# Transformer forward pass with mixed attention, convolution and gated feed-forward layers

A Trainium2 kernel in Tile, and a series of changes to it. Each change is traced through the code, then its result is given.

`block1` runs two layers of `ffn1`, `mixer1` and `ffn1` over the residual `xs`, and further layers with modulation and a context stream follow. `load_w` brings weights by DMA into `wraw`; ScalarE copies them to `hi` and VectorE writes the remainder to `lo`, with three slots for each of the three. TensorE accumulates products of these pairs in PSUM pools that are opened per stage beside the two slots of `tp`, and ScalarE or VectorE evicts them. Between weight groups, `tick` advances the generators in `side`, which prepare the modulation of the later layers. The framework derives the waits from the tiles that each instruction reads and writes, a tile takes its slot at its first write, and `after` adds order between the accumulation groups of one bank.

## The inputs

The reference program's inputs, by name, type and shape:

~~~text
x: float32 [1, 256, 1024]
positions: int32 [1, 256]
ffn1_norm: float32 [2, 1024]
ffn1_gate: float32 [2, 1024, 2816]
ffn1_up: float32 [2, 1024, 2816]
ffn1_down: float32 [2, 2816, 1024]
mix_norm: float32 [2, 1024]
w_in: float32 [2, 1024, 2304]
pool_w: float32 [2, 4, 64, 64]
pool_scale: float32 [2, 256]
conv_w: float32 [2, 31, 256]
conv_b: float32 [2, 256]
conv_ln_g: float32 [2, 256]
conv_ln_b: float32 [2, 256]
w_out: float32 [2, 1024, 1024]
ffn2_norm: float32 [2, 1024]
ffn2_gate: float32 [2, 1024, 2816]
ffn2_up: float32 [2, 1024, 2816]
ffn2_down: float32 [2, 2816, 1024]
final_norm: float32 [1024]
c_2: float32 [1, 1024]
ctx_2: float32 [1, 256, 1024]
c_ctx_2: float32 [1024]
w_ada_2: float32 [2, 1024, 6144]
b_ada_2: float32 [2, 6144]
norm_g_2: float32 [2, 4, 1024]
w_in_ab_2: float32 [1, 1024, 2560]
a_w_s_2: float32 [1, 4, 128, 128]
a_b_s_2: float32 [1, 4, 128]
a_v_g_2: float32 [1, 512]
b_rpb_2: float32 [1, 8, 15, 31]
w_out_ab_2: float32 [1, 1024, 1024]
w_qkv_c_2: float32 [1, 1024, 1536]
c_q_g_2: float32 [1, 64]
c_k_g_2: float32 [1, 64]
w_out_c_2: float32 [1, 1024, 1024]
w_up_2: float32 [2, 1024, 5632]
conv_w_2: float32 [2, 3, 5632]
conv_b_2: float32 [2, 5632]
w_down_2: float32 [2, 2816, 1024]
~~~

## The kernel

This version passes the check below. Parts that the changes do not touch are left out, as marked.

~~~python
import math
from contextlib import ExitStack
import numpy as np
import concourse.bass as bass
import concourse.tile as tile
from concourse import mybir
F32 = mybir.dt.float32
F32R = mybir.dt.float32r
I32 = mybir.dt.int32
AF = mybir.ActivationFunctionType
ALU = mybir.AluOpType
AX = mybir.AxisListType
PSUM = bass.MemoryType.PSUM
NOSYNC = mybir.DependencyInfo(mybir.DependencyClass.NoSync, mybir.DependencyReason.DATA)
D, DFF, S = 1024, 2816, 256
KD, KF = D // 128, DFF // 128
NEG = -1e30
NMM, NSP, NPY = 2, 3, 1
NHOLD = 2
HK, KM = 1, 1
KN = 20
EM = 6
RA, RB = 0.45, 2.4
SCALE = 0.125
RSQRT = (0.27405939, -4.24202642, 5.26542766, -0.903489949, 1.70681203)
TWO_PI = 2.0 * math.pi
def _const_tables():
    col = {}
    parts = []
    def put(name, arr):
        arr = np.asarray(arr, np.float32).reshape(128, -1)
        o = sum(p.shape[1] for p in parts)
        col[name] = (o, o + arr.shape[1])
        parts.append(arr)
# ... lines 35 to 38 left out
    dm = np.where(cnt > 0, np.log(np.maximum(cnt, 1).astype(np.float64)), NEG)
    for name, m in (("causal", cm), ("dil", dm)):
        put(name, np.concatenate([m[:128, :128], m[128:, :256]], axis=1))
    wnd = np.array([[2, 4], [8, 16]])
# ... lines 43 to 54 left out
def _rpb_index():
    q, k = np.arange(256)[:, None], np.arange(256)[None, :]
    r, qc, kr, kc = q // 64, q % 64, k // 64, k % 64
    c0 = np.clip(qc - 8, 0, 48)
    inside = (kc >= c0) & (kc < c0 + 16)
    idx = (kr - r + 7) * 31 + (kc - qc + 15)
    return np.where(inside, idx, 15 * 31)
def _cols(v):
    v = np.asarray(v)
    return np.ascontiguousarray(v.reshape(-1, 128).T)
def _fm(w, n0, n1):
    w = np.asarray(w)[:, n0:n1]
    return w.reshape(-1, 128, (n1 - n0) // 256, 256).transpose(2, 1, 0, 3)
def _tm(w, n0, n1, width=512):
    w = np.asarray(w)[:, n0:n1]
    return w.reshape(-1, 128, (n1 - n0) // width, width).transpose(2, 1, 0, 3)
_QKV = ((256, 768), (1024, 1536), (768, 1024), (1536, 1792))
# ... lines 72 to 93 left out
    def put(name, arr):
        o = sum(p.shape[1] for p in parts)
        col[name] = (o, o + arr.shape[1])
        parts.append(arr)
# ... lines 98 to 108 left out
_PLAIN = ["final_norm", "w_ada_2", "b_ada_2", "norm_g_2", "a_b_s_2", "c_q_g_2", "c_k_g_2"]
def build(tc, a, out, col, ccol, stop=99):
    nc = tc.nc
    V, A, P, T = nc.vector, nc.scalar, nc.gpsimd, nc.tensor
    with ExitStack() as ctx:
        _build(ctx, tc, nc, V, A, P, T, a, out, col, ccol, stop)
def _build(ctx, tc, nc, V, A, P, T, a, out, col, ccol, stop):
    def pool(name, bufs, space=None, stack=None, side=None):
        kw = dict(space=space) if space is not None else {}
        if side is not None:
            kw["side"] = side
        return (stack or ctx).enter_context(tc.tile_pool(name=name, bufs=bufs, reuse_waits="tile", **kw))
    const = pool("const", 1)
    wraw = pool("wraw", 3)
    whi = pool("whi", 3)
    wlo = pool("wlo", 3)
    res = pool("res", 1)
    small = pool("small", 3)
    pn = pool("pn", 2)
    tp = pool("tp", 2, PSUM)
    xs = res.tile([128, 2, D], F32, name="xs")
    xc = res.tile([128, 2, D], F32, name="xc")
    cst = const.tile([128, a["consts"].shape[1]], F32, name="cst")
    par = const.tile([128, a["params"].shape[1]], F32, name="par")
# ... lines 133 to 138 left out
    junk = res.tile([128, 512], F32, name="junk")
    xT = [res.tile([128, KD, 512], F32R, name=n) for n in ("xTh", "xTl")]
    def C(name):
        lo, hi = ccol[name]
        return cst[:, lo:hi]
    def pcol(name, i):
        lo, _ = col[name]
        return par[:, lo + i:lo + i + 1]
# ... lines 147 to 150 left out
    def load_w(src, split=2):
        srcs = src if isinstance(src, list) else [src]
        k, n = sum(x.shape[1] for x in srcs), srcs[0].shape[2]
        raw = wraw.tile([128, 2048], F32, name="raw")[:, :k * n].rearrange("p (k n) -> p k n", n=n)
        k0 = 0
        for x in srcs:
            nc.sync.dma_start(raw[:, k0:k0 + x.shape[1]], x)
            k0 += x.shape[1]
        hi = whi.tile([128, 2048], F32R, name="hi")[:, :k * n].rearrange("p (k n) -> p k n", n=n)
        lo = wlo.tile([128, 2048], F32R, name="lo")[:, :k * n].rearrange("p (k n) -> p k n", n=n)
        step = -(-k // split)
        behind = hold.pop(0) if hold else ()
        for k0 in range(0, k, step):
            s = slice(k0, min(k, k0 + step))
            f = A.activation(hi[:, s], raw[:, s], AF.Copy)
            e = V.tensor_tensor(lo[:, s], raw[:, s], hi[:, s].bitcast(F32), op=ALU.subtract)
            for x, y in zip((f, e), behind):
                after(x, y)
        last_lo[:] = [e]
        return hi, lo
# ... lines 171 to 177 left out
    def after(first, last):
        tc.add_manual_dep(first.ins, last.ins.name, NOSYNC, reason="groups of one bank in turn")
    def split(hi, lo, src, scale=None):
        return (A.activation(hi, src, AF.Copy),
                V.tensor_tensor(lo, src, hi.bitcast(F32), op=ALU.subtract))
    def rsqrt(v, n, root=1.0):
        y, t, u, w = (small.tile([128, n], F32, name=f"rs{i}", tag=f"rs{i}_{n}") for i in range(4))
# ... lines 185 to 196 left out
    def rstd(ssum, n, count, eps):
        v = small.tile([128, n], F32, name="rv", tag=f"rv{n}")
        V.tensor_scalar(v, ssum, count * eps, None, op0=ALU.add)
        return rsqrt(v, n, math.sqrt(count))
    def sumsq(tts):
        ss = small.tile([128, 4, 2], F32, name="ss")
        for tt in tts:
            for h in range(2):
                A.activation(junk, xs[:, tt, h * 512:(h + 1) * 512], AF.Square,
                             accum_out=ss[:, tt, h:h + 1])
        return ss
    def rms_cols(ss, t0, nt):
        v = small.tile([128, nt], F32, name="ssv", tag=f"ssv{nt}")
        V.scalar_tensor_tensor(v, ss[:, t0:t0 + nt, 0], D * 1e-6, ss[:, t0:t0 + nt, 1],
                               op0=ALU.add, op1=ALU.add)
        return rsqrt(v, nt, math.sqrt(D))
    class Norm1:
        def __init__(self, gname, l):
            self.gain, self.l = gname, l
            self.ss, self.done = None, 0
        def half(self):
            h, self.done = self.done, self.done + 1
            if h == 0:
                self.ss = small.tile([128, 2, 2], F32, name="ssp")
# ... lines 221 to 223 left out
            for k in range(4 * h, 4 * h + 4, 2):
                ps = tp.tile([128, 2, 256], F32, name="xtp", tag="tp")
# ... lines 226 to 235 left out
        def finish(self):
            while self.done < 2:
                self.half()
            r = rms_cols(self.ss, 0, 2)
            pr = tp.tile([128, 256], F32, name="prb", tag="tp")
            for tt in range(2):
                T.matmul(pr[:, tt * 128:(tt + 1) * 128], r[:, tt:tt + 1].to_broadcast([128, 128]), ident,
                         start=True, stop=True)
            rb = pn.tile([128, 256], F32, name="rb", tag="dg")
            A.activation(rb, pr, AF.Copy)
            return r, rb
    def fm_pair(mm, w, mcols, n, name):
        ps = mm.tile([128, 2, n], F32, name=name, tag="mm")
        last = None
        for j in range(2):
            for k in range(KD):
                f, e = mm3(ps[:, j], w, xT, (slice(None), k, slice(j * 128, (j + 1) * 128)),
                           (slice(None), k, slice(0, n)), k == 0, k == KD - 1)
                if k == 0 and last is not None:
                    after(f, last)
            last = e
        return ps
    def ffn1(norm, nxt, wg, wu, wd, l, after_mixer, nside=0, early=None, between=None):
        with ExitStack() as st:
            work = pool("fwork", 2, stack=st, side="right")
            hp = pool("fh", 1, stack=st, side="right")
            banks = [pool(n, b, PSUM, st) for n, b in (("fa", 2), ("fb", 4))]
            turn = iter((banks[:1] * 2 if after_mixer else []) + (banks[1:] * 4 + banks[:1] * 2) * 8)
            side_steps(8)
            r, rb = norm.finish()
            rh = small.tile([128, 2], F32, name="rh")
            V.tensor_scalar(rh, r, 0.5, None, op0=ALU.mult)
            hT = [hp.tile([128, KF, 256], F32R, name=n) for n in ("hTh", "hTl")]
            for m in range(0, KF, 2):
                cg = load_w(wg[m // 2])
                cu = load_w(wu[m // 2])
                if early is not None and m in (0, EM):
                    next(early)
                pg = fm_pair(next(turn), cg, m, 256, "pg")
                pu = fm_pair(next(turn), cu, m, 256, "pu")
                g = work.tile([128, 2, 256], F32, name="g")
                V.tensor_tensor(g, pg, rb[:, None, :].to_broadcast([128, 2, 256]), op=ALU.mult)
                A.activation(g, g, AF.Silu)
                h = work.tile([128, 2, 256], F32, name="h")
                V.tensor_tensor(h, pu, g, op=ALU.mult)
                split(hT[0][:, m:m + 2], hT[1][:, m:m + 2], h)
                tick(nside)
            if between is not None:
                between()
            for half in range(2):
                bank = banks[half == (nxt is None)]
                py = [bank.tile([128, 512], F32, name="py", tag="mm") for _ in range(2)]
                for k0 in range(0, KF, 4):
                    k1 = min(KF, k0 + 4)
                    if nxt and half and k0 == KN:
                        nxt.half()
                    cd = load_w(wd[half][:, k0:k1])
                    ks = [(k, tt) for k in range(k0, k1) for tt in range(2)]
                    if half and k1 == KF:
                        ks.sort(key=lambda x: x[1])
                    for k, tt in ks:
                            mm3(py[tt], hT, cd, (slice(None), k, slice(tt * 128, tt * 128 + 128)),
                                (slice(None), k - k0), k == 0, k == KF - 1)
                    tick(nside)
                for tt in range(2):
                    xv = xs[:, tt, half * 512:(half + 1) * 512]
                    V.scalar_tensor_tensor(xv, py[tt], rh[:, tt:tt + 1], xv, op0=ALU.mult, op1=ALU.add)
    def rope_tables():
        with ExitStack() as st:
            w = pool("rwork", 1, stack=st)
            pi = w.tile([128, 2], I32, name="pi")
            nc.sync.dma_start(pi, a["pos"])
            pf = w.tile([128, 2], F32, name="pf")
            V.tensor_copy(pf, pi)
            ang = w.tile([128, 2, 8], F32, name="ang")
            for tt in range(2):
                V.tensor_scalar(ang[:, tt], C("inv"), pf[:, tt:tt + 1], None, op0=ALU.mult)
            kk = w.tile([128, 2, 8], F32, name="kk")
# ... lines 314 to 329 left out
    def bc_mid(ap, n):
        return ap[:, None, :].to_broadcast([128, n, ap.shape[-1]])
    def mixer1(norm, nxt, l):
        w_fm, w_tm, w_out = a["w_in_fm"][l], a["w_in_tm"][l], a["w_out"][l]
        with ExitStack() as st:
# ... lines 335 to 345 left out
            ga = pn.tile([128, 2, 256], F32, name="ga", tag="xv", bufs=3)
            V.tensor_tensor(ga, pa, rb2, op=ALU.mult)
            gg = pn.tile([128, 2, 256], F32, name="gg", tag="xv", bufs=3)
            V.tensor_tensor(gg, pg, rb2, op=ALU.mult)
            A.activation(gg, gg, AF.Tanh, scale=0.5)
            hc = keep.tile([128, 2, 30 + 256], F32, name="hc")
            P.memset(hc[:, :, 0:30], 0.0)
            V.scalar_tensor_tensor(hc[:, :, 30:], gg, 1.0, ga, op0=ALU.add, op1=ALU.mult)
            qkv = keep.tile([128, 2, 1536], F32, name="qkv")
            def qkv_part(n):
                cw = [load_w(w_tm[n][:, k0:k0 + 4]) for k0 in (0, 4)]
                pq = [mm.tile([128, 512], F32, name="pq", tag="mm") for _ in range(2)]
                for k in range(KD):
                    for tt in range(2):
                        mm3(pq[tt], xT, cw[k // 4], (slice(None), k, slice(tt * 128, tt * 128 + 128)),
                            (slice(None), k % 4), k == 0, k == KD - 1)
                for tt in range(2):
                    A.activation(qkv[:, tt, n * 512:(n + 1) * 512], pq[tt], AF.Copy,
                                 scale=r[:, tt:tt + 1])
            def scores(qo, mask, name):
                v8 = qkv[:, :, qo:qo + 512].rearrange("p t (h d) -> p t h d", d=64)
                t1, t2 = v8[:, :, :, 0:8], v8[:, :, :, 8:16]
                cb, sb = (t[:, :, None, :].to_broadcast([128, 2, 8, 8]) for t in (cs, sn))
                rt = [work.tile([128, 2, 8, 8], F32, name=f"rt{i}", bufs=1) for i in range(4)]
                V.tensor_tensor(rt[0], t1, cb, op=ALU.mult)
                V.tensor_tensor(rt[1], t2, sb, op=ALU.mult)
                V.tensor_tensor(rt[2], t2, cb, op=ALU.mult)
                V.tensor_tensor(rt[3], t1, sb, op=ALU.mult)
                V.tensor_tensor(t1, rt[0], rt[1], op=ALU.subtract)
                V.tensor_tensor(t2, rt[2], rt[3], op=ALU.add)
                qkT = keep.tile([128, 4, 256], F32, name="qkT")
                for tt in range(2):
                    ps = tp.tile([128, 4, 128], F32, name="pqk", tag="tp")
                    for b in range(4):
                        T.transpose(ps[:, b], qkv[:, tt, qo + b * 128:qo + (b + 1) * 128], ident)
                    A.activation(qkT[:, :, tt * 128:(tt + 1) * 128], ps, AF.Copy)
                e0 = work.tile([128, 4, 128], F32, name="e0", bufs=1)
                e1 = work.tile([128, 4, 256], F32, name="e1", bufs=1)
                mx = small.tile([128, 8], F32, name="mx")
                den = small.tile([128, 8], F32, name="den")
                for qt in range(2):
                    nk = 128 + 128 * qt
                    pss = [ta.tile([128, 2, nk], F32, name="ps", tag="ta") for _ in range(2)]
                    for i in range(2):
                        for par in range(2):
                            hs = slice(64 * par, 64 * par + 64)
                            T.matmul(pss[par][:, i], qkT[hs, i, qt * 128:qt * 128 + 128], qkT[hs, 2 + i, 0:nk],
                                     start=True, stop=True)
                    mk = mask[:, 0:128] if qt == 0 else mask[:, 128:384]
                    for par in range(2):
                        e = (e0, e1)[qt][:, 2 * par:2 * par + 2]
                        c0 = 4 * qt + 2 * par
                        mc = slice(c0, c0 + 2)
                        V.scalar_tensor_tensor(e, pss[par], SCALE, bc_mid(mk, 2), op0=ALU.mult, op1=ALU.add)
                        V.reduce_max(mx[:, mc], e, axis=AX.X, negate=True)
                        for i in range(2):
                            A.activation(e[:, i], e[:, i], AF.Exp, bias=mx[:, c0 + i:c0 + i + 1],
                                         accum_out=den[:, c0 + i:c0 + i + 1])
                        V.reciprocal(den[:, mc], den[:, mc])
                        V.tensor_tensor(e, e, den[:, mc, None].to_broadcast([128, 2, nk]), op=ALU.mult)
                pt0 = keep.tile([128, 4, 256], F32, name=f"pt0{name}")
                pt1 = keep.tile([128, 4, 128], F32, name=f"pt1{name}")
                for src, ko, dst in ((e0, 0, pt0[:, :, 0:128]), (e1, 0, pt0[:, :, 128:256]), (e1, 128, pt1)):
                    ps = tp.tile([128, 4, 128], F32, name="ppt", tag="tp")
                    for h in range(4):
                        T.transpose(ps[:, h], src[:, h, ko:ko + 128], ident)
                    A.activation(dst, ps, AF.Copy)
                return pt0, pt1
            def values(pt, vo, m0):
                pt0, pt1 = pt
                for j in range(2):
                    ps = ta.tile([128, 256], F32, name="pyv", tag="ta")
# ... lines 418 to 423 left out
            def pool_mix(pp):
                up = keep.tile([128, 2, 16 + 256], F32, name="up")
                P.memset(up[:, :, 0:16], 0.0)
                V.tensor_tensor(up[:, :, 16:], pp, rb2, op=ALU.mult)
                s2 = work.tile([128, 2, 272], F32, name="s2", bufs=1)
                P.tensor_tensor(s2[:, :, 1:], up[:, :, 1:], up[:, :, :-1], op=ALU.add)
                s4 = work.tile([128, 2, 272], F32, name="s4", bufs=1)
                P.tensor_tensor(s4[:, :, 3:], s2[:, :, 3:], s2[:, :, 1:-2], op=ALU.add)
                s8 = work.tile([128, 272], F32, name="s8", bufs=1)
                P.tensor_tensor(s8[:, 7:], s4[:, 1, 7:], s4[:, 1, 3:-4], op=ALU.add)
                s16 = work.tile([128, 272], F32, name="s16", bufs=1)
                P.tensor_tensor(s16[:, 15:], s8[:, 15:], s8[:, 7:-8], op=ALU.add)
                sums = ((s2[0:64, 0], s4[64:128, 0]), (s8[0:64], s16[64:128]))
                pl = keep.tile([128, 2, 256], F32, name="pl")
                rw, rc = C("pool_rw"), C("pool_rc").rearrange("p (j t) -> p j t", j=2)
                for j in range(2):
                    for s in range(2):
                        hs = slice(64 * s, 64 * s + 64)
                        sv = sums[j][s]
                        e = work.tile([128, 16], F32, name="pe16")
                        P.tensor_tensor(e[hs], sv[:, 16:32], rc[hs, j], op=ALU.mult)
                        P.tensor_tensor(pl[hs, j, 0:16], e[hs], up[hs, j, 16:32], op=ALU.subtract)
                        V.scalar_tensor_tensor(pl[hs, j, 16:], sv[:, 32:], rw[hs, j:j + 1], up[hs, j, 32:],
                                               op0=ALU.mult, op1=ALU.subtract)
                for j in range(2):
                    ps = tp.tile([128, 256], F32, name="pps", tag="tp")
                    for s in range(2):
                        hs = slice(64 * s, 64 * s + 64)
                        T.matmul(ps[hs], poolw[hs, l, j, :], pl[hs, j, :], start=True, stop=True)
                    sc = pcol("pool_scale", l * 2 + j)
                    A.activation(mixT[0][:, j], ps, AF.Copy, scale=sc)
                    V.scalar_tensor_tensor(mixT[1][:, j], ps, sc, mixT[0][:, j].bitcast(F32),
                                           op0=ALU.mult, op1=ALU.subtract)
            def conv_module():
                yc = keep.tile([128, 2, 256], F32, name="yc")
                for t in range(31):
                    pr = work.tile([128, 256], F32, name="pr", bufs=3)
                    A.activation(pr if t else yc[:, 1], hc[:, 1, t:t + 256], AF.Copy,
                                 scale=pcol("conv_w", (l * 31 + t) * 2 + 1))
                    if t:
                        P.tensor_tensor(yc[:, 1], yc[:, 1], pr, op=ALU.add)
                for t in range(31):
                    w = pcol("conv_w", (l * 31 + t) * 2)
                    src = hc[:, 0, t:t + 256]
                    if t == 0:
                        V.tensor_scalar(yc[:, 0], src, w, None, op0=ALU.mult)
                    else:
                        V.scalar_tensor_tensor(yc[:, 0], src, w, yc[:, 0], op0=ALU.mult, op1=ALU.add)
                for j in range(2):
                    A.activation(yc[:, j], yc[:, j], AF.Identity, scale=0.5, bias=pcol("conv_b", l * 2 + j))
                pm = ta.tile([128, 256], F32, name="pm", tag="ta")
                for j in range(2):
                    T.matmul(pm, mean.to_broadcast([128, 128]), yc[:, j], start=j == 0, stop=j == 1)
                for j in range(2):
                    V.tensor_tensor(yc[:, j], yc[:, j], pm, op=ALU.subtract)
                sq = work.tile([128, 2, 272], F32, name="sq", tag="s2", bufs=1)[:, :, :256]
                A.activation(sq, yc, AF.Square)
                pv = tp.tile([128, 2], F32, name="pv", tag="tp")
                for tt in range(2):
                    for j in range(2):
                        T.matmul(pv[:, tt:tt + 1], sq[:, j, tt * 128:tt * 128 + 128], mean,
                                 start=j == 0 and tt == 0, stop=j == 1, skip_group_check=True)
                rl = rstd(pv, 2, 1.0, 1e-5)
                prl = tp.tile([128, 256], F32, name="prl", tag="tp")
                for tt in range(2):
                    T.matmul(prl[:, tt * 128:(tt + 1) * 128], rl[:, tt:tt + 1].to_broadcast([128, 128]),
                             ident, start=True, stop=True)
                for j in range(2):
                    V.tensor_tensor(yc[:, j], yc[:, j], prl, op=ALU.mult)
                    A.activation(yc[:, j], yc[:, j], AF.Identity, scale=pcol("conv_ln_g", l * 2 + j),
                                 bias=pcol("conv_ln_b", l * 2 + j))
                th = work.tile([128, 2, 272], F32, name="th", tag="s4", bufs=1)[:, :, :256]
                A.activation(th, yc, AF.Tanh, scale=0.5)
                V.scalar_tensor_tensor(yc, th, 1.0, yc, op0=ALU.add, op1=ALU.mult)
                A.activation(mixT[0][:, 6:8], yc, AF.Copy, scale=0.5)
                V.scalar_tensor_tensor(mixT[1][:, 6:8], yc, 0.5, mixT[0][:, 6:8].bitcast(F32),
                                       op0=ALU.mult, op1=ALU.subtract)
            qkv_part(0)
            qkv_part(1)
            pt_moba = scores(0, C("causal"), "m")
            pp = fm_pair(mm, load_w(w_fm[2]), 0, 256, "pp")
            pool_mix(pp)
            qkv_part(2)
            pt_dil = scores(512, C("dil"), "d")
            conv_module()
            values(pt_moba, 1024, 2)
            values(pt_dil, 1280, 4)
            po = [[mm.tile([128, 512], F32, name="po", tag="mm") for _ in range(2)] for _ in range(2)]
            for k0 in range(0, KD, 2):
                cw = load_w(w_out[k0 // 2])
                def part(k, half):
                    for tt in range(2):
                        mm3(po[tt][half], mixT, cw, (slice(None), k, slice(tt * 128, tt * 128 + 128)),
                            (slice(None), k - k0, slice(half * 512, half * 512 + 512)), k == 0, k == KD - 1)
                ks = (k0, k0 + 1)
                for k, half in ([(k, h) for k in ks for h in range(2)] if k0 < KD - 2 else
                                [(k, h) for h in range(2) for k in ks]):
                    part(k, half)
                    if k == KD - 1:
# ... lines 523 to 525 left out
                        if half == 0:
                            nxt.half()
    def row_bc(src, n=128):
        return src.rearrange("(o d) -> o d", o=1).to_broadcast([n, src.shape[0]])
    scr = ctx.enter_context(tc.tile_pool(name="scr", bufs=1, space=bass.MemoryType.DRAM))
    sc_c = const.tile([128, 2, KD], F32, name="sc_c")
    ones = const.tile([128, 1], F32, name="ones")
    P.memset(ones, 1.0)
    mean = const.tile([128, 1], F32, name="mean")
    P.memset(mean, 1.0 / 256)
    poolw = const.tile([128, 2, 2, 64], F32, name="poolw")
    cs = const.tile([128, 2, 8], F32, name="cs")
    sn = const.tile([128, 2, 8], F32, name="sn")
    def setup():
        nc.sync.dma_start(par[:, 16:], a["params"][:, 16:])
        for s, n in enumerate(("c_2", "c_ctx_2")):
            lo, hi = col[n]
            A.activation(sc_c[:, s], par[:, lo:hi], AF.Silu)
        yield
        nc.sync.dma_start(cst[:, 128:], a["consts"][:, 128:])
        nc.sync.dma_start(poolw, a["pool_w"])
        nc.sync.dma_start(xc, a["ctx_2"].rearrange("(t p) d -> p t d", p=128))
        rope_tables()
        yield
    mods = [(const.tile([128, 6, KD, 2], F32, name=f"modc{l}"),
             scr.tile([2, 2, 2, 512], F32, name=f"rows{l}")) for l in range(2)]
    aacc = [res.tile([128, 1024], F32, name=f"aacc{s}") for s in range(2)]
    def ada(l, v):
        modc, rows = mods[l]
        ns = 2 if l == 0 or v < 2 else 1
        for k in range(KD):
            if k % 2 == 0:
                raw = wraw.tile([128, 2048], F32, name="raw").rearrange("p (k n) -> p k n", k=2)
# ... lines 559 to 571 left out
        ps = tp.tile([128, 512], F32, name="par_", tag="tp")[:nr]
# ... lines 573 to 577 left out
        br = pn.tile([128, 512], F32, name="abr", tag="xv", bufs=3)[:nr]
# ... lines 579 to 582 left out
        if v % 3 < 2:
            pt = tp.tile([128, 4, 128], F32, name="padt", tag="tp")[:, :, :nr]
# ... lines 585 to 589 left out
        else:
            i = v // 3
            gp = pn.tile([128, 512], F32, name="agp", tag="xv", bufs=3)[:nr]
# ... lines 593 to 599 left out
    def ada_steps(l):
        for v in range(6):
            yield from ada(l, v)
    side = [ada_steps(l) for l in range(2)]
    owed, left = [0.0], [0]
    def side_steps(n):
        owed[0], left[0] = 0.0, n
    def tick(n, l=0):
        owed[0] += n
        while owed[0] >= 1 and left[0] > 0:
            owed[0] -= 1
            left[0] -= 1
            next(side[l], None)
    def block1():
        norms = [Norm1(g, l) for l in range(2) for g in ("ffn1_norm", "mix_norm", "ffn2_norm")] + [None]
        for l in range(2):
            n = norms[3 * l:]
            ffn1(n[0], n[1], a["ffn1_gate"][l], a["ffn1_up"][l], a["ffn1_down"][l], l, False, RA, (setup(), None)[l])
            mixer1(n[1], n[2], l)
            ffn1(n[2], n[3], a["ffn2_gate"][l], a["ffn2_up"][l], a["ffn2_down"][l], l, True, (RA, 0.0)[l],
                 between=(None, even_ctx)[l])
    def final_norm1():
        ss = sumsq((0, 1))
        r = rms_cols(ss, 0, 2)
        for h in range(2):
            hs = slice(512 * h, 512 * h + 512)
            gB = pn.tile([128, 512], F32, name="gB", tag="xv", bufs=3)
            nc.sync.dma_start(gB, row_bc(a["final_norm"][hs]))
            for tt in range(2):
                V.scalar_tensor_tensor(xs[:, tt, hs], xs[:, tt, hs], r[:, tt:tt + 1], gB,
                                       op0=ALU.mult, op1=ALU.mult)
    def X(tt):
        return xs[:, tt] if tt < 2 else xc[:, tt - 2]
    def modulation(l, i, ns):
        modc = mods[l][0]
        t = pn.tile([128, KD, 2], F32, name="acol")
# ... lines 636 to 640 left out
    def squares(tt, dst):
        for h in range(2):
            A.activation(junk, X(tt)[:, h * 512:(h + 1) * 512], AF.Square, accum_out=dst[:, h:h + 1])
    def stats2(s):
        ss = small.tile([128, 2, 2], F32, name="ssp")
        for t in range(2):
            squares(2 * s + t, ss[:, t])
        r = rms_cols(ss, 0, 2)
        dg = pn.tile([128, 2, 128], F32, name="dg")
        for t in range(2):
            V.tensor_scalar(dg[:, t], ident, r[:, t:t + 1], None, op0=ALU.mult)
        return dg
    def prenorm2(s, mod, src=None, dg=None):
# ... lines 654 to 656 left out
        for k in range(0, KD, 2):
            ps = tp.tile([128, 2, 256], F32, name="xtp", tag="tp")
            v = pn.tile([128, 2, 256], F32, name="xv", bufs=3)
# ... lines 660 to 671 left out
    def gate_rows(rows, i, ns):
        for s in range(ns):
            nc.sync.dma_start(aacc[s], row_bc(rows[i, s].rearrange("h n -> (h n)")))
        return aacc
    def post_evict(src, tt, c0, gB, ysb, ss, i):
        n = src.shape[-1]
        A.activation(junk[:, :n], src, AF.Square, accum_out=ss[:, tt, i:i + 1])
        def gated():
            V.tensor_tensor(ysb[:, tt, c0:c0 + n], src, gB[:, c0:c0 + n], op=ALU.mult)
        if i < 2:
            gated()
        else:
            return gated
    def post_apply(tt, ysb, ss, gated, dst=None):
        if gated:
            v = small.tile([128, 1], F32, name="ssv", tag="ssv1")
# ... lines 688 to 698 left out
    def tm_tiles(mms, lhs, w, tts, name, cut=False):
        cw = [load_w(w[:, k0:k0 + 4]) for k0 in (0, 4)]
        for i, tt in enumerate(tts):
            n = 256 if cut and tt == tts[-1] else 512
            for c0 in range(0, 512, n):
                ps = mms[min(i, len(mms) - 1)].tile([128, 512], F32, name=name, tag="mm")[:, :n]
# ... lines 705 to 708 left out
    def fm_wide(mm, w, j, name, streams=(0, 1)):
        ps = mm.tile([128, 512], F32, name=name, tag="mm")
# ... lines 711 to 716 left out
    def mm3_pair(ps, l, r, lf, rf):
        halves = [slice(64 * s, 64 * s + 64) for s in range(2)]
        for li, ri in ((0, 0), (0, 1), (1, 0)):
            for s, hs in enumerate(halves):
                T.matmul(ps[s], l[li][(hs,) + lf], r[ri][(hs,) + rf], start=(li, ri) == (0, 0),
                         stop=li == 1, skip_group_check=True)
    def transpose_to(dst, e, nb):
        ps = tp.tile([128, nb, 128], F32, name="ppt", tag="tp")
        for b in range(nb):
            T.transpose(ps[:, b], e[:, b * 128:(b + 1) * 128], ident)
        A.activation(dst, ps, AF.Copy)
    def pv_pair(py, v, pt, cols, nkt, last):
        ends = []
        for kt in range(nkt):
# ... lines 731 to 753 left out
            def norm():
                parts = prenorm2(s, mod, ysb[:, 2 * s:2 * s + 2])
                if ysb.shape[1] == 2:
                    hold[:] = [()] + [parts[HK]] * NHOLD
            return norm
    def out_norm(l, ns, w_out, lhs, mms, keep, mod):
        rows = mods[l][1]
        ysb = keep.tile([128, 2 * ns, D], F32, name="ysb")
        ss = small.tile([128, 4, 3], F32, name="ss3")
        sq = [small.tile([128, 2, 2], F32, name="ssp") for _ in range(2)]
# ... lines 764 to 778 left out
    def even_ctx():
        carry.append(modulation(0, 0, 2))
        prenorm2(1, carry[0], dg=stats2(1))
    def mixer_even(l, mod, mod_next):
# ... lines 783 to 785 left out
        with ExitStack() as st:
# ... lines 787 to 789 left out
            qT = [keep.tile([128, 4, 512], F32R, name=n) for n in ("qTh", "qTl")]
            kT = [keep.tile([128, 4, 512], F32R, name=n) for n in ("kTh", "kTl")]
            vb = keep.tile([128, 4, 512], F32, name="vb")
            vn = gm.tile([128, 4, 512], F32, name="vn")
            u = [t[:, h * 512:h * 512 + 512] for t in aacc for h in range(2)]
            st6 = small.tile([128, 4, 6], F32, name="st6")
            mv = small.tile([128, 4, 2], F32, name="mv")
            def gmlp():
                wst = pn.tile([128, 4, 128], F32, name="wst", tag="xv", bufs=3)
                nc.sync.dma_start(wst, a["a_w_s_t"])
                bsB = pn.tile([128, 4, 128], F32, name="bsB", tag="xv", bufs=3)
                nc.sync.dma_start(bsB.rearrange("p g i -> p (g i)"),
                                  row_bc(a["a_b_s_2"][l // 2].rearrange("g i -> (g i)")))
                for g in range(4):
                    ps = tp.tile([128, 4, 128], F32, name="psg", tag="tp")
                    for tt in tts:
                        T.matmul(ps[:, tt], vn[:, tt, g * 128:(g + 1) * 128], wst[:, g], start=True, stop=True)
                    ya = pn.tile([128, 4, 128], F32, name="ya", tag="xv", bufs=3)
# ... lines 808 to 811 left out
            with ExitStack() as st2:
# ... lines 813 to 817 left out
                def va(tt):
                    ps = mm.tile([128, 512], F32, name="pva", tag="mm")
# ... lines 820 to 825 left out
                def u_part(c, w, streams):
                    cs_ = slice(256 * streams[0], 256 * streams[-1] + 256)
                    for j in range(2):
                        ps = fm_wide(mm, w, j, "pfm", streams)
                        A.activation(u[2 * c + j][:, cs_], ps[:, cs_], AF.Gelu_apprx_tanh)
# ... lines 831 to 851 left out
            with ExitStack() as st2:
# ... lines 853 to 855 left out
                def biases(i):
                    rp = []
                    for s in range(2):
                        rp.append(pn.tile([128, 2, 256], F32, name="rp", tag="xv", bufs=3))
                        nc.sync.dma_start(rp[s], a["rpb"][2 * i + s])
                    return rp
                def weights(i, qt, rp):
                    ps = [sp.tile([128, 512], F32, name="psx", tag="s") for _ in range(2)]
                    mm3_pair(ps, qT, kT, (i, slice(qt * 128, qt * 128 + 128)), (i,))
                    mx = small.tile([128, 2], F32, name="mx2", bufs=4)
                    den = small.tile([128, 2], F32, name="den2", bufs=4)
                    es = [work.tile([128, 512], F32, name="ex") for _ in range(2)]
                    pt = [work.tile([128, 4, 128], F32, name="ptx") for _ in range(2)]
# ... lines 869 to 878 left out
                for i in range(4):
# ... lines 880 to 888 left out
                    py = pyp.tile([128, 2, 256], F32, name="pyb")
# ... lines 890 to 894 left out
                    ps = [sp.tile([128, 2, 256], F32, name="psc", tag="s") for _ in range(2)]
# ... lines 896 to 899 left out
                    for s in range(2):
                        mx = small.tile([128, 2], F32, name="mx2", bufs=4)
                        den = small.tile([128, 2], F32, name="den2", bufs=4)
                        V.reduce_max(mx, ps[s], axis=AX.X, negate=True)
                        V.tensor_scalar(mx, mx, SCALE, None, op0=ALU.mult)
                        e = work.tile([128, 512], F32, name="ex")
# ... lines 906 to 912 left out
                        pt.append(work.tile([128, 4, 128], F32, name="ptx"))
# ... lines 914 to 928 left out
    def conv_ffn(l, ns, mod_next, dst=None):
# ... lines 930 to 932 left out
        with ExitStack() as st:
# ... lines 934 to 936 left out
            ysb = xc if ns == 1 else keep.tile([128, 2 * ns, D], F32, name="ysb")
            ss = small.tile([128, 4, 3], F32, name="ss3")
            sq = [small.tile([128, 2, 2], F32, name="ssp") for _ in range(2)] if dst is None else None
            gmax = max(g1 - g0 for g0, g1 in groups)
            hT = [keep.tile([128, gmax, n], F32R, name=nm) for nm in ("chh", "chl")]
            tts = tuple(range(2 * ns))
            side_steps(24)
            def act(pa, pg, ms, hi, lo, nseg):
                shape = [128, len(pa), 256 * nseg]
                ta = work.tile([128, 512], F32, name="ta")[:, :shape[1] * shape[2]]
                tg = work.tile([128, 512], F32, name="tg")[:, :shape[1] * shape[2]]
# ... lines 948 to 954 left out
            def down(half, g0, g1, tail):
                cols = [[(0, 256), (256, 512)] if tail and t == tts[-1] else [(0, 512)] for t in tts]
                ps = [[mm.tile([128, 512], F32, name="pyd", tag="mm")[:, :c1 - c0] for c0, c1 in cols[t]] for t in tts]
                def one(t, k, cw, kb, i=None):
                    for j, (c0, c1) in enumerate(cols[t]):
                        if i in (None, j):
                            mm3(ps[t][j], hT, cw, (slice(None), k, slice(t * 128, t * 128 + 128)),
                                (slice(None), k - kb, slice(c0, c1)), k == 0, k == g1 - g0 - 1)
# ... lines 963 to 978 left out
            def down_last(g0, g1):
                cw = [load_w([w_down[h][:, k:k + 2] for h in range(2)]) for k in range(g0, g1, 2)]
                for t in tts:
                    ps = [mm.tile([128, 512], F32, name="pyd", tag="mm") for _ in range(2)]
# ... lines 983 to 1027 left out
                def finish(tt, gated):
                    f = tile_after(tt, ysb, ss, gated, mod, sq, dst)
                    if f:
                        later.append(f)
# ... lines 1032 to 1045 left out
    def mixer_odd(l, mod_next):
        w_qkv, w_out = a["w_qkv"], a["w_out_c"]
        mixT = [t[:, :, 256:] for t in xT]
        with ExitStack() as st:
            keep = pool("okeep", 1, stack=st)
            qT = keep.tile([128, 16, 256], F32R, name="qTo")
            kT = [keep.tile([128, 4, 512], F32R, name=n) for n in ("kToh", "kTol")]
            kr = xc[:, 0].rearrange("p (t n) -> p t n", t=4)
            vv = xc[:, 1].rearrange("p (t n) -> p t n", t=4)
            st1 = ExitStack()
            mm = pool("omm", 6, PSUM, st1)
            st2 = ExitStack()
            work = pool("owork", 1, stack=st2, side="right")
            gq = work.tile([128, 2, 64], F32, name="gq")
            nc.sync.dma_start(gq[:, 0], row_bc(a["c_q_g_2"][l // 2]))
            nc.sync.dma_start(gq[:, 1], row_bc(a["c_k_g_2"][l // 2]))
            axc, axs = (C(n).rearrange("p (t d) -> p t d", t=2) for n in ("axc", "axs"))
            tab = work.tile([128, 2, 2, 4, 32], F32, name="tab")
            for w in range(2):
                for tt in range(2):
                    for i, (src, o) in enumerate(((axc, 0), (axs, 32), (axs, 0), (axc, 32))):
                        P.tensor_tensor(tab[:, w, tt, i], src[:, tt], gq[:, w, o:o + 32], op=ALU.mult)
            ssk = small.tile([128, 4, 4], F32, name="ssk")
            ssx = [small.tile([128, 2, 8], F32, name=f"ssx{c}") for c in range(2)]
            rq = []
            def head_sumsq(src, dst, nh):
                sq = work.tile([128, 512], F32, name="sq", tag="eo", bufs=4).rearrange("p (h d) -> p h d", d=64)[:, :nh]
                A.activation(sq.rearrange("p h d -> p (h d)"), src, AF.Square)
                V.reduce_sum(dst, sq, axis=AX.X)
            def rope(src, tb, nh):
                t = [work.tile([128, 8, 32], F32, name=f"rp{i}")[:, :nh] for i in range(4)]
                for i, o in enumerate((0, 32, 0, 32)):
                    V.tensor_tensor(t[i], src[:, :, o:o + 32], bc_mid(tb[:, i], nh), op=ALU.mult)
                return t
            pending = []
            def behind(f, *args):
                pending.append((f, args))
            def flush():
                for f, args in pending:
                    f(*args)
                pending.clear()
            def transpose_q(qs, dst):
                ps = tp.tile([128, 4, 128], F32, name="pqt", tag="tp")
                for b in range(4):
                    T.transpose(ps[:, b], qs[:, b].bitcast(F32), ident)
                A.activation(dst, ps, AF.Copy)
            def transpose_k(kd, tt):
                ps = tp.tile([128, 4, 128], F32, name="pkt", tag="tp")
                for g in range(4):
                    T.transpose(ps[:, g], kd[:, g].rearrange("p s d -> p (s d)"), ident)
                split(*(t[:, :, tt * 128:(tt + 1) * 128] for t in kT), ps)
            def q_part(c):
                for tt, pq in tm_tiles([mm], xT, w_qkv[c], (0, 1), "pq"):
                    flush()
                    head_sumsq(pq, ssx[c][:, tt], 8)
                    t = rope(pq.rearrange("p (h d) -> p h d", d=64), tab[:, 0, tt], 8)
                    qr = pn.tile([128, 512], F32, name="qr", tag="xv", bufs=3)
                    q3 = qr.rearrange("p (h d) -> p h d", d=64)
                    for i, (o, op) in enumerate(((0, ALU.subtract), (32, ALU.add))):
                        P.tensor_tensor(q3[:, :, o:o + 32], t[2 * i], t[2 * i + 1], op=op)
                    for h0 in (0, 4):
                        qs = pn.tile([128, 4, 128], F32R, name="qs", tag="xv", bufs=3)
                        split(qs[:, :, :64], qs[:, :, 64:], q3[:, h0:h0 + 4])
                        behind(transpose_q, qs, qT[:, 8 * c + h0:8 * c + h0 + 4, tt * 128:(tt + 1) * 128])
                r = rstd(ssx[c].rearrange("p t h -> p (t h)"), 16, 64, 1e-6)
                rs = small.tile([128, 16], F32, name=f"rq{c}")
                V.tensor_scalar(rs, r, SCALE, None, op0=ALU.mult)
                rq.append(rs.rearrange("p (t h) -> p t h", t=2))
            q_part(0)
            for tt, pk in tm_tiles([mm], xT, w_qkv[2], (0, 1, 2, 3), "pkv"):
                flush()
                head_sumsq(pk[:, :256], ssk[:, tt], 4)
                A.activation(kr[:, tt], pk[:, :256], AF.Copy)
                A.activation(vv[:, tt], pk[:, 256:], AF.Copy)
                rk = rstd(ssk[:, tt], 4, 64, 1e-6)
                k3 = kr[:, tt].rearrange("p (h d) -> p h d", d=64)
                kd = pn.tile([128, 4, 2, 64], F32, name="kd", tag="xv", bufs=3)
                k4 = k3[:, :, None, :].to_broadcast([128, 4, 2, 64])
                if tt < 2:
                    t = rope(k3, tab[:, 1, tt], 4)
                    V.tensor_tensor(k3[:, :, 0:32], t[0], t[1], op=ALU.subtract)
                    V.tensor_tensor(k3[:, :, 32:64], t[2], t[3], op=ALU.add)
                else:
# ... lines 1129 to 1136 left out
            def attend(i):
                py = pyp.tile([128, 256], F32, name="pyo")
# ... lines 1139 to 1141 left out
                for qt in range(2):
                    qs = slice(qt * 128, qt * 128 + 128)
                    ps = [sp.tile([128, 512], F32, name="pso") for _ in range(2)]
# ... lines 1145 to 1149 left out
                    mx = small.tile([128, 2], F32, name="mx2", bufs=4)
                    den = small.tile([128, 2], F32, name="den2", bufs=4)
                    sc = rq[i // 4][:, qt, 2 * (i % 4):2 * (i % 4) + 2]
                    es = [work.tile([128, 512], F32, name="eo", bufs=4) for _ in range(2)]
                    pt = [work.tile([128, 4, 128], F32, name="pto", bufs=4) for _ in range(2)]
# ... lines 1155 to 1183 left out
def kernel(**inputs):
# ... lines 1185 to 1188 left out
    aps = {n: nc.dram_tensor(f"in_{n}", v.shape, mybir.dt.from_np(v.dtype), kind="ExternalInput").ap()
           for n, v in arrays.items()}
    out = nc.dram_tensor("out_0", (S, D), F32, kind="ExternalOutput").ap()
# ... lines 1192 to 1196 left out
~~~

## The check

Each version is built for the chip and then run in the instruction-level simulator with its race detector on. The run must end, and the outputs must be finite and agree with the reference within bounds. A version can fail by a data race (a PSUM bank conflict among them), a semaphore race, a deadlock, NaN or inf, wrong values, a read of memory that it has not written, or a refusal by the build. The simulator fills memory that was never written with NaN and refuses most reads of bytes that still belong to an earlier tile. Tile gives a tile its slot at its first write; tiles of one tag take their slots in the order in which the code first writes them, while other ready work may be reordered; a deadlock over slots is found when the kernel is built.

## Change 1, to the kernel above

~~~diff
--- before.py
+++ after.py
@@ -367,12 +367,12 @@
                 t1, t2 = v8[:, :, :, 0:8], v8[:, :, :, 8:16]
                 cb, sb = (t[:, :, None, :].to_broadcast([128, 2, 8, 8]) for t in (cs, sn))
                 rt = [work.tile([128, 2, 8, 8], F32, name=f"rt{i}", bufs=1) for i in range(4)]
-                V.tensor_tensor(rt[0], t1, cb, op=ALU.mult)
-                V.tensor_tensor(rt[1], t2, sb, op=ALU.mult)
-                V.tensor_tensor(rt[2], t2, cb, op=ALU.mult)
-                V.tensor_tensor(rt[3], t1, sb, op=ALU.mult)
-                V.tensor_tensor(t1, rt[0], rt[1], op=ALU.subtract)
-                V.tensor_tensor(t2, rt[2], rt[3], op=ALU.add)
+                P.tensor_tensor(rt[0], t1, cb, op=ALU.mult)
+                P.tensor_tensor(rt[1], t2, sb, op=ALU.mult)
+                P.tensor_tensor(rt[2], t2, cb, op=ALU.mult)
+                P.tensor_tensor(rt[3], t1, sb, op=ALU.mult)
+                P.tensor_tensor(t1, rt[0], rt[1], op=ALU.subtract)
+                P.tensor_tensor(t2, rt[2], rt[3], op=ALU.add)
                 qkT = keep.tile([128, 4, 256], F32, name="qkT")
                 for tt in range(2):
                     ps = tp.tile([128, 4, 128], F32, name="pqk", tag="tp")
~~~

The change moves the six rotary `tensor_tensor` operations in `scores` from the vector engine to GpSimd, with operands and order unchanged. Two things are to be checked: whether every operand of the six, `qkv` through `t1` and `t2`, `cs`, `sn` and `rt`, lies in SBUF, and whether the in-place writes of `t1` and `t2` fall after all four products have read them and before the transposes into `pqk`.

`qkv` comes from `keep` and `rt` from `work`. The kernel already gives GpSimd tiles of both pools: `P.memset(hc[:, :, 0:30], 0.0)` writes a `keep` tile, and `P.tensor_tensor(s2[:, :, 1:], up[:, :, 1:], up[:, :, :-1], op=ALU.add)` writes a `work` tile. `cs` and `sn` come from `const = pool("const", 1)`, which names no space and so lies in SBUF. The Trainium skill's page GPSIMD Engine Reference gives that engine no PSUM access; none of the six operations needs it. All operands span the same 128 partitions, so in the two in-place writes each core reads `rt` partitions that it wrote itself.

`t1` is read by the products into `rt[0]` and `rt[3]`, and `t2` by those into `rt[1]` and `rt[2]`. The two in-place writes read only `rt`. Each is traced after all four products, and write-after-read tracking holds it behind the readers of its columns.

The transposes read `qkv[:, tt, qo + b * 128:qo + (b + 1) * 128]`, four blocks covering the 512 columns that hold `t1` and `t2`. They are traced later and wait for both writes, across engines.

Verdict: it passes the check.

Result: the version passed the check.

## Change 2, on top of change 1

~~~diff
--- before.py
+++ after.py
@@ -15,6 +15,7 @@
 D, DFF, S = 1024, 2816, 256
 KD, KF = D // 128, DFF // 128
 NEG = -1e30
+NPOOL, PRB = 8, 3
 NMM, NSP, NPY = 2, 3, 1
 NHOLD = 2
 HK, KM = 1, 1
@@ -456,19 +457,22 @@
                                            op0=ALU.mult, op1=ALU.subtract)
             def conv_module():
                 yc = keep.tile([128, 2, 256], F32, name="yc")
-                for t in range(31):
-                    pr = work.tile([128, 256], F32, name="pr", bufs=3)
-                    A.activation(pr if t else yc[:, 1], hc[:, 1, t:t + 256], AF.Copy,
+                yp = keep.tile([128, 256], F32, name="yp")
+                for t in range(NPOOL):
+                    pr = work.tile([128, 256], F32, name="pr", bufs=PRB)
+                    A.activation(pr if t else yp, hc[:, 1, t:t + 256], AF.Copy,
                                  scale=pcol("conv_w", (l * 31 + t) * 2 + 1))
                     if t:
-                        P.tensor_tensor(yc[:, 1], yc[:, 1], pr, op=ALU.add)
-                for t in range(31):
-                    w = pcol("conv_w", (l * 31 + t) * 2)
-                    src = hc[:, 0, t:t + 256]
-                    if t == 0:
-                        V.tensor_scalar(yc[:, 0], src, w, None, op0=ALU.mult)
-                    else:
-                        V.scalar_tensor_tensor(yc[:, 0], src, w, yc[:, 0], op0=ALU.mult, op1=ALU.add)
+                        P.tensor_tensor(yp, yp, pr, op=ALU.add)
+                for j, t0 in ((0, 0), (1, NPOOL)):
+                    for t in range(t0, 31):
+                        w = pcol("conv_w", (l * 31 + t) * 2 + j)
+                        src = hc[:, j, t:t + 256]
+                        if t == t0:
+                            V.tensor_scalar(yc[:, j], src, w, None, op0=ALU.mult)
+                        else:
+                            V.scalar_tensor_tensor(yc[:, j], src, w, yc[:, j], op0=ALU.mult, op1=ALU.add)
+                V.tensor_tensor(yc[:, 1], yc[:, 1], yp, op=ALU.add)
                 for j in range(2):
                     A.activation(yc[:, j], yc[:, j], AF.Identity, scale=0.5, bias=pcol("conv_b", l * 2 + j))
                 pm = ta.tile([128, 256], F32, name="pm", tag="ta")
@@ -499,9 +503,9 @@
                 V.scalar_tensor_tensor(mixT[1][:, 6:8], yc, 0.5, mixT[0][:, 6:8].bitcast(F32),
                                        op0=ALU.mult, op1=ALU.subtract)
             qkv_part(0)
+            pp = fm_pair(mm, load_w(w_fm[2]), 0, 256, "pp")
+            pt_moba = scores(0, C("causal"), "m")
             qkv_part(1)
-            pt_moba = scores(0, C("causal"), "m")
-            pp = fm_pair(mm, load_w(w_fm[2]), 0, 256, "pp")
             pool_mix(pp)
             qkv_part(2)
             pt_dil = scores(512, C("dil"), "d")
~~~

The change accumulates the first `NPOOL` taps of the second convolution half in a new tile `yp`, the rest on the vector engine, and issues `pp` and `scores(0)` before `qkv_part(1)`. Two things are to be checked: whether `mm` has slots for `qkv_part(1)`'s `pq` tiles while `pp` waits for `pool_mix`, and whether `yp` and `yc[:, 1]` together count each of the 31 taps once.

`po` makes 2 × 2 tiles of tag `mm` that accumulate together over all eight `k`, so `mm` has at least four slots. `pp` takes one and `qkv_part(1)` takes two, three in all. The two `pq` tiles of `qkv_part(0)` are freed by `A.activation(qkv[:, tt, n * 512:(n + 1) * 512], pq[tt], AF.Copy,`, which needs nothing issued later. `pp` is freed by the write of `up[:, :, 16:]` in `pool_mix`, which needs no result of `qkv_part(1)`. No circle forms.

`scores(0, C("causal"), "m")` reads columns 0 to 511 of `qkv`, which `qkv_part(0)` writes; `qkv_part(1)` writes 512 to 1023. The new order leaves its inputs complete.

For `j` = 1, ScalarE writes tap 0 into `yp` and GpSimd adds taps 1 to 7. The pair `(1, NPOOL)` starts VectorE at tap 8 with a plain write and runs to tap 30: 8 + 23 = 31 taps, none twice. The pair `(0, 0)` gives `yc[:, 0]` all 31. `V.tensor_tensor(yc[:, 1], yc[:, 1], yp, op=ALU.add)` joins the sums before the bias activation reads `yc`.

Verdict: it passes the check.

Result: the version passed the check.

## Change 3, to the kernel above

~~~diff
--- before.py
+++ after.py
@@ -15,12 +15,13 @@
 D, DFF, S = 1024, 2816, 256
 KD, KF = D // 128, DFF // 128
 NEG = -1e30
+NPOOL, PRB = 8, 3
 NMM, NSP, NPY = 2, 3, 1
 NHOLD = 2
 HK, KM = 1, 1
 KN = 20
 EM = 6
-RA, RB = 0.45, 2.4
+RA, RB = 0.27, 2.4
 SCALE = 0.125
 RSQRT = (0.27405939, -4.24202642, 5.26542766, -0.903489949, 1.70681203)
 TWO_PI = 2.0 * math.pi
@@ -124,6 +125,8 @@
     wlo = pool("wlo", 3)
     res = pool("res", 1)
     small = pool("small", 3)
+    small.tile([128, 24], F32, name="pad", bufs=1)
+    pool("padr", 1, side="right").tile([128, 24], F32, name="padr")
     pn = pool("pn", 2)
     tp = pool("tp", 2, PSUM)
     xs = res.tile([128, 2, D], F32, name="xs")
@@ -259,9 +262,9 @@
         with ExitStack() as st:
             work = pool("fwork", 2, stack=st, side="right")
             hp = pool("fh", 1, stack=st, side="right")
-            banks = [pool(n, b, PSUM, st) for n, b in (("fa", 2), ("fb", 4))]
-            turn = iter((banks[:1] * 2 if after_mixer else []) + (banks[1:] * 4 + banks[:1] * 2) * 8)
-            side_steps(8)
+            banks = [pool(n, b, PSUM, st) for n, b in (("fa", 1), ("fb", 2))]
+            turn = iter((banks[:1] if after_mixer else []) + (banks[1:] * 2 + banks[:1]) * 8)
+            side_steps(6)
             r, rb = norm.finish()
             rh = small.tile([128, 2], F32, name="rh")
             V.tensor_scalar(rh, r, 0.5, None, op0=ALU.mult)
@@ -499,9 +502,9 @@
                 V.scalar_tensor_tensor(mixT[1][:, 6:8], yc, 0.5, mixT[0][:, 6:8].bitcast(F32),
                                        op0=ALU.mult, op1=ALU.subtract)
             qkv_part(0)
+            pp = fm_pair(mm, load_w(w_fm[2]), 0, 256, "pp")
+            pt_moba = scores(0, C("causal"), "m")
             qkv_part(1)
-            pt_moba = scores(0, C("causal"), "m")
-            pp = fm_pair(mm, load_w(w_fm[2]), 0, 256, "pp")
             pool_mix(pp)
             qkv_part(2)
             pt_dil = scores(512, C("dil"), "d")
@@ -616,7 +619,7 @@
             n = norms[3 * l:]
             ffn1(n[0], n[1], a["ffn1_gate"][l], a["ffn1_up"][l], a["ffn1_down"][l], l, False, RA, (setup(), None)[l])
             mixer1(n[1], n[2], l)
-            ffn1(n[2], n[3], a["ffn2_gate"][l], a["ffn2_up"][l], a["ffn2_down"][l], l, True, (RA, 0.0)[l],
+            ffn1(n[2], n[3], a["ffn2_gate"][l], a["ffn2_up"][l], a["ffn2_down"][l], l, True, RA,
                  between=(None, even_ctx)[l])
     def final_norm1():
         ss = sumsq((0, 1))
@@ -1066,7 +1069,7 @@
                     for i, (src, o) in enumerate(((axc, 0), (axs, 32), (axs, 0), (axc, 32))):
                         P.tensor_tensor(tab[:, w, tt, i], src[:, tt], gq[:, w, o:o + 32], op=ALU.mult)
             ssk = small.tile([128, 4, 4], F32, name="ssk")
-            ssx = [small.tile([128, 2, 8], F32, name=f"ssx{c}") for c in range(2)]
+            ssx = [small.tile([128, 2, 8], F32, name=f"ssx{c}", bufs=1) for c in range(2)]
             rq = []
             def head_sumsq(src, dst, nh):
                 sq = work.tile([128, 512], F32, name="sq", tag="eo", bufs=4).rearrange("p (h d) -> p h d", d=64)[:, :nh]
@@ -1108,7 +1111,7 @@
                         split(qs[:, :, :64], qs[:, :, 64:], q3[:, h0:h0 + 4])
                         behind(transpose_q, qs, qT[:, 8 * c + h0:8 * c + h0 + 4, tt * 128:(tt + 1) * 128])
                 r = rstd(ssx[c].rearrange("p t h -> p (t h)"), 16, 64, 1e-6)
-                rs = small.tile([128, 16], F32, name=f"rq{c}")
+                rs = small.tile([128, 16], F32, name=f"rq{c}", bufs=1)
                 V.tensor_scalar(rs, r, SCALE, None, op0=ALU.mult)
                 rq.append(rs.rearrange("p (t h) -> p t h", t=2))
             q_part(0)
~~~

The change shrinks pools `fa` and `fb` to one and two buffers, respreads the side steps over four `ffn1` calls, reorders `mixer1`, adds padding tiles and sets some `small` tiles to one buffer. Two things are to be checked: whether `ada_steps(0)` has written what `even_ctx` reads when `between` runs, and whether both `py` tiles of a half can hold slots in their `bank` at once.

Each `ffn1` call ticks 11 times in its `m` loop and 6 times per half, 23 in all; 23 × 0.27 = 6.21 yields six steps, the cap of `side_steps(6)`. Three calls give 18, and 11 × 0.27 = 2.97 adds two before `between`. Whether 20 steps are enough is not settled here; the slots of `py` decide the build whatever the steps wrote.

With `nxt` present, `banks[half == (nxt is None)]` is `fb`, two slots, in half 0 and `fa`, now one slot, in half 1. `py` is still two tiles of tag `mm`. In half 1 of the first call, `ks` begins (0, 0), (0, 1): `py[0]` takes the only slot and `py[1]` waits. `py[0]` frees it only after its `k` = 21 product and the `V.scalar_tensor_tensor` that reads it.

Matmuls of `py[0]` may run ahead, but every `cd` is also read for `py[1]`. The `hi` tiles of `k0` = 0, 4 and 8 therefore fill the three slots of `whi`. The `cd` of `k0` = 12 gets none, so `py[0]` stops after `k` = 11 and never frees `fa`. The build deadlocks.

Verdict: it deadlocks.

Result: the version deadlocked.

~~~text
DeadlockException: Deadlock detected!
Tile py_1774 (needed by I-1786, InstMatmult from kernel.py::177) is waiting for a slot of tag 'mm' of pool 'fa' (bufs=1); all of that tag's slots are held by py_1773.
Tile hi_1879 (needed by I-1881, InstActivation from kernel.py::168) is waiting for a slot of tag 'hi' (without tag= or offset=, a tile's tag is its name) of pool 'whi' (bufs=3); all of that tag's slots are held by hi_1777, hi_1809, hi_1847.
Tile raw_1982 (needed by I-1983, InstDMACopy from kernel.py::562) is waiting for a slot of tag 'raw' (without tag= or offset=, a tile's tag is its name) of pool 'wraw' (bufs=3); all of that tag's slots are held by raw_1877, raw_1909, raw_1962.
If the tiles on a line above must be live at the same time, raise bufs= for their tag or give some of them another tag.
[cut]
~~~

## Change 4, to the kernel above

~~~diff
--- before.py
+++ after.py
@@ -259,9 +259,9 @@
         with ExitStack() as st:
             work = pool("fwork", 2, stack=st, side="right")
             hp = pool("fh", 1, stack=st, side="right")
-            banks = [pool(n, b, PSUM, st) for n, b in (("fa", 2), ("fb", 4))]
-            turn = iter((banks[:1] * 2 if after_mixer else []) + (banks[1:] * 4 + banks[:1] * 2) * 8)
-            side_steps(8)
+            banks = [pool(n, b, PSUM, st) for n, b in (("fa", 1), ("fb", 2))]
+            turn = iter((banks[:1] if after_mixer else []) + (banks[1:] * 2 + banks[:1]) * 8)
+            side_steps(6)
             r, rb = norm.finish()
             rh = small.tile([128, 2], F32, name="rh")
             V.tensor_scalar(rh, r, 0.5, None, op0=ALU.mult)
~~~

The change cuts the PSUM pools `fa` and `fb` in `ffn1` to one and two buffers, shortens the `turn` pattern to match and lowers `side_steps` from 8 to 6. Two things are to be checked: whether the two `py` tiles that accumulate together in each half both get slots from `bank`, and whether the steps of `ada_steps(0)` still finish before their results are read.

`banks[0]` is `fa` with one slot and `banks[1]` is `fb` with two. For a call with `nxt`, the index `half == (nxt is None)` picks `fb` in half 0 and `fa` in half 1. `py = [bank.tile([128, 512], F32, name="py", tag="mm") for _ in range(2)]` needs two slots in either. In half 1 of the first call, `py[0]` takes the slot of `fa` at `k` = 0. `py[1]` must wait until the final `V.scalar_tensor_tensor` has read `py[0]`, which needs `k` = 21.

Six groups of up to four `k` load six `cd`, each read for both tiles. With `py[1]` stopped, the first three keep all three slots of `whi`. The fourth, for `k` = 12 to 15, has no `hi`; `py[0]` cannot pass `k` = 11, so the slot of `fa` is never released. The circle is closed.

For the steps, 23 × 0.45 = 10.35 is now cut at six. Three calls give 18 where the passing kernel gave 24, and the last call's rate is 0.0. Whether that shortfall of six does harm is not settled here; the two `py` tiles deadlock the build whatever the steps wrote.

Verdict: it deadlocks.

Result: the version deadlocked.

~~~text
DeadlockException: Deadlock detected!
Tile py_1781 (needed by I-1793, InstMatmult from kernel.py::174) is waiting for a slot of tag 'mm' of pool 'fa' (bufs=1); all of that tag's slots are held by py_1780.
Tile hi_1880 (needed by I-1882, InstActivation from kernel.py::165) is waiting for a slot of tag 'hi' (without tag= or offset=, a tile's tag is its name) of pool 'whi' (bufs=3); all of that tag's slots are held by hi_1784, hi_1816, hi_1848.
Tile raw_2040 (needed by I-2041, InstDMACopy from kernel.py::157) is waiting for a slot of tag 'raw' (without tag= or offset=, a tile's tag is its name) of pool 'wraw' (bufs=3); all of that tag's slots are held by raw_1878, raw_1910, raw_1963.
If the tiles on a line above must be live at the same time, raise bufs= for their tag or give some of them another tag.
[cut]
~~~

## Change 5, on top of change 2

~~~diff
--- before.py
+++ after.py
@@ -21,7 +21,7 @@
 HK, KM = 1, 1
 KN = 20
 EM = 6
-RA, RB = 0.45, 2.4
+RA, RB = 0.27, 2.4
 SCALE = 0.125
 RSQRT = (0.27405939, -4.24202642, 5.26542766, -0.903489949, 1.70681203)
 TWO_PI = 2.0 * math.pi
@@ -125,6 +125,8 @@
     wlo = pool("wlo", 3)
     res = pool("res", 1)
     small = pool("small", 3)
+    small.tile([128, 24], F32, name="pad", bufs=1)
+    pool("padr", 1, side="right").tile([128, 24], F32, name="padr")
     pn = pool("pn", 2)
     tp = pool("tp", 2, PSUM)
     xs = res.tile([128, 2, D], F32, name="xs")
@@ -138,7 +140,8 @@
                               a["x"][tt * 128:(tt + 1) * 128, h * 512:(h + 1) * 512])
     nc.sync.dma_start(par[:, :16], a["params"][:, :16])
     junk = res.tile([128, 512], F32, name="junk")
-    xT = [res.tile([128, KD, 512], F32R, name=n) for n in ("xTh", "xTl")]
+    xx = res.tile([128, KD, 2, 512], F32R, name="xT")
+    xT = [xx[:, :, i] for i in range(2)]
     def C(name):
         lo, hi = ccol[name]
         return cst[:, lo:hi]
@@ -256,13 +259,23 @@
                     after(f, last)
             last = e
         return ps
+    def fm_both(mm, w, name):
+        ps = mm.tile([128, 2, 2, 256], F32, name=name, tag="mm")
+        for j in range(2):
+            js = slice(j * 128, (j + 1) * 128)
+            for k in range(KD):
+                T.matmul(ps[:, j], w[0][:, k, js], xx[:, k, :, 0:256], start=k == 0, stop=False,
+                         skip_group_check=True)
+                T.matmul(ps[:, j, 0], w[1][:, k, js], xx[:, k, 0, 0:256], start=False, stop=k == KD - 1,
+                         skip_group_check=True)
+        return ps
     def ffn1(norm, nxt, wg, wu, wd, l, after_mixer, nside=0, early=None, between=None):
         with ExitStack() as st:
             work = pool("fwork", 2, stack=st, side="right")
             hp = pool("fh", 1, stack=st, side="right")
-            banks = [pool(n, b, PSUM, st) for n, b in (("fa", 2), ("fb", 4))]
-            turn = iter((banks[:1] * 2 if after_mixer else []) + (banks[1:] * 4 + banks[:1] * 2) * 8)
-            side_steps(8)
+            banks = [pool(n, b, PSUM, st) for n, b in (("fa", 1), ("fb", 2))]
+            turn = iter((banks[:1] if after_mixer else []) + (banks[1:] * 2 + banks[:1]) * 8)
+            side_steps(6)
             r, rb = norm.finish()
             rh = small.tile([128, 2], F32, name="rh")
             V.tensor_scalar(rh, r, 0.5, None, op0=ALU.mult)
@@ -272,13 +285,17 @@
                 cu = load_w(wu[m // 2])
                 if early is not None and m in (0, EM):
                     next(early)
-                pg = fm_pair(next(turn), cg, m, 256, "pg")
-                pu = fm_pair(next(turn), cu, m, 256, "pu")
+                pg = fm_both(next(turn), cg, "pg")
+                pu = fm_both(next(turn), cu, "pu")
                 g = work.tile([128, 2, 256], F32, name="g")
-                V.tensor_tensor(g, pg, rb[:, None, :].to_broadcast([128, 2, 256]), op=ALU.mult)
+                A.activation(g, pg[:, :, 1], AF.Copy)
+                V.tensor_tensor(g, pg[:, :, 0], g, op=ALU.add)
+                V.tensor_tensor(g, g, rb[:, None, :].to_broadcast([128, 2, 256]), op=ALU.mult)
                 A.activation(g, g, AF.Silu)
                 h = work.tile([128, 2, 256], F32, name="h")
-                V.tensor_tensor(h, pu, g, op=ALU.mult)
+                A.activation(h, pu[:, :, 1], AF.Copy)
+                V.tensor_tensor(h, pu[:, :, 0], h, op=ALU.add)
+                V.tensor_tensor(h, h, g, op=ALU.mult)
                 split(hT[0][:, m:m + 2], hT[1][:, m:m + 2], h)
                 tick(nside)
             if between is not None:
@@ -368,12 +385,12 @@
                 t1, t2 = v8[:, :, :, 0:8], v8[:, :, :, 8:16]
                 cb, sb = (t[:, :, None, :].to_broadcast([128, 2, 8, 8]) for t in (cs, sn))
                 rt = [work.tile([128, 2, 8, 8], F32, name=f"rt{i}", bufs=1) for i in range(4)]
-                P.tensor_tensor(rt[0], t1, cb, op=ALU.mult)
-                P.tensor_tensor(rt[1], t2, sb, op=ALU.mult)
-                P.tensor_tensor(rt[2], t2, cb, op=ALU.mult)
-                P.tensor_tensor(rt[3], t1, sb, op=ALU.mult)
-                P.tensor_tensor(t1, rt[0], rt[1], op=ALU.subtract)
-                P.tensor_tensor(t2, rt[2], rt[3], op=ALU.add)
+                V.tensor_tensor(rt[0], t1, cb, op=ALU.mult)
+                V.tensor_tensor(rt[1], t2, sb, op=ALU.mult)
+                V.tensor_tensor(rt[2], t2, cb, op=ALU.mult)
+                V.tensor_tensor(rt[3], t1, sb, op=ALU.mult)
+                V.tensor_tensor(t1, rt[0], rt[1], op=ALU.subtract)
+                V.tensor_tensor(t2, rt[2], rt[3], op=ALU.add)
                 qkT = keep.tile([128, 4, 256], F32, name="qkT")
                 for tt in range(2):
                     ps = tp.tile([128, 4, 128], F32, name="pqk", tag="tp")
@@ -620,7 +637,7 @@
             n = norms[3 * l:]
             ffn1(n[0], n[1], a["ffn1_gate"][l], a["ffn1_up"][l], a["ffn1_down"][l], l, False, RA, (setup(), None)[l])
             mixer1(n[1], n[2], l)
-            ffn1(n[2], n[3], a["ffn2_gate"][l], a["ffn2_up"][l], a["ffn2_down"][l], l, True, (RA, 0.0)[l],
+            ffn1(n[2], n[3], a["ffn2_gate"][l], a["ffn2_up"][l], a["ffn2_down"][l], l, True, RA,
                  between=(None, even_ctx)[l])
     def final_norm1():
         ss = sumsq((0, 1))
@@ -1070,7 +1087,7 @@
                     for i, (src, o) in enumerate(((axc, 0), (axs, 32), (axs, 0), (axc, 32))):
                         P.tensor_tensor(tab[:, w, tt, i], src[:, tt], gq[:, w, o:o + 32], op=ALU.mult)
             ssk = small.tile([128, 4, 4], F32, name="ssk")
-            ssx = [small.tile([128, 2, 8], F32, name=f"ssx{c}") for c in range(2)]
+            ssx = [small.tile([128, 2, 8], F32, name=f"ssx{c}", bufs=1) for c in range(2)]
             rq = []
             def head_sumsq(src, dst, nh):
                 sq = work.tile([128, 512], F32, name="sq", tag="eo", bufs=4).rearrange("p (h d) -> p h d", d=64)[:, :nh]
@@ -1112,7 +1129,7 @@
                         split(qs[:, :, :64], qs[:, :, 64:], q3[:, h0:h0 + 4])
                         behind(transpose_q, qs, qT[:, 8 * c + h0:8 * c + h0 + 4, tt * 128:(tt + 1) * 128])
                 r = rstd(ssx[c].rearrange("p t h -> p (t h)"), 16, 64, 1e-6)
-                rs = small.tile([128, 16], F32, name=f"rq{c}")
+                rs = small.tile([128, 16], F32, name=f"rq{c}", bufs=1)
                 V.tensor_scalar(rs, r, SCALE, None, op0=ALU.mult)
                 rq.append(rs.rearrange("p (t h) -> p t h", t=2))
             q_part(0)
~~~

The change merges `xT` into `xx`, adds `fm_both` with two-bank tiles, cuts `fa` and `fb` to one and two buffers, returns the rotary operations to the vector engine and spreads side steps over all four `ffn1` calls. Two things are to be checked: whether the `start` flags in `fm_both` keep both halves of each `ps[:, j]` bank accumulating correctly, and whether `ada_steps(0)` has written what `even_ctx` reads when `between` runs.

`ps` in `fm_both` is 2 × 2 × 256 fp32, 4 KiB, so `ps[:, j]` is exactly one 2 KiB bank. The `start` matmul at `k` = 0 writes all 512 columns of it. By the Trainium skill's page PSUM — Partial Sum Buffer, it clears that bank's bits only and sets those of the columns it writes, so the later products into both halves add. This place holds.

Three calls give six steps each (23 × 0.27 = 6.21) and the fourth `m` loop adds two (2.97), so 20 precede `between`. Whether that is enough is not settled here.

The diff has no hunk at `py = [bank.tile([128, 512], F32, name="py", tag="mm") for _ in range(2)]`: `py` remains two tiles. Half 1 of the first call takes them from `fa`, which has one slot. `py[0]` holds it until its sum over 22 `k` is read; `py[1]` waits at `k` = 0. Each `cd` is read for both, so three unfinished `cd` hold all three `whi` slots. The fourth gets no `hi`, `py[0]` stops after `k` = 11, and `fa` is never freed. The build deadlocks.

Verdict: it deadlocks.

Result: the version deadlocked.

~~~text
DeadlockException: Deadlock detected!
Tile py_1465 (needed by I-1477, InstMatmult from kernel.py::178) is waiting for a slot of tag 'mm' of pool 'fa' (bufs=1); all of that tag's slots are held by py_1464.
Tile hi_1570 (needed by I-1572, InstActivation from kernel.py::169) is waiting for a slot of tag 'hi' (without tag= or offset=, a tile's tag is its name) of pool 'whi' (bufs=3); all of that tag's slots are held by hi_1468, hi_1500, hi_1538.
Tile raw_1673 (needed by I-1674, InstDMACopy from kernel.py::580) is waiting for a slot of tag 'raw' (without tag= or offset=, a tile's tag is its name) of pool 'wraw' (bufs=3); all of that tag's slots are held by raw_1568, raw_1600, raw_1653.
If the tiles on a line above must be live at the same time, raise bufs= for their tag or give some of them another tag.
[cut]
~~~
